# A change to a kernel

A Trainium2 kernel in raw Bass. Each change is traced through the code before it is run; then its result is given, and at the end why.

## The inputs

From the reference program:

~~~python
D_MODEL = 1024
BATCH = 1
SEQ = 512
DEPTH = 1
DEC_BATCH = 1
DEC_SEQ = 32
PAST_LEN = 1024
CHUNK = 64
EPS = 1e-6
N_MOD = 6
RWKV_HEAD_DIM = 64
RWKV_DIM = D_MODEL
RWKV_HEADS = RWKV_DIM // RWKV_HEAD_DIM
DECAY_LORA = 64
AAA_LORA = 64
GATE_LORA = 128
RWKV_PROJ = 3 * RWKV_DIM + DECAY_LORA + AAA_LORA + GATE_LORA
LN_X_EPS = 64e-5
GLA_HEADS = 4
GLA_DK_TOTAL = D_MODEL // 2
GLA_DV_TOTAL = D_MODEL
GLA_DK = GLA_DK_TOTAL // GLA_HEADS
GLA_DV = GLA_DV_TOTAL // GLA_HEADS
GLA_GATE_RANK = 16
GLA_GATE_NORM = 16.0
GLA_PROJ = 2 * GLA_DK_TOTAL + 2 * GLA_DV_TOTAL + GLA_GATE_RANK
GATE_PROJ = 2 * D_MODEL
IN_PROJ = RWKV_PROJ + GLA_PROJ + GATE_PROJ
N_GROUPS = 4
EXPERTS_PER_GROUP = 8
N_EXPERTS = N_GROUPS * EXPERTS_PER_GROUP
TOP_K = 2
EXPERT_FF = 512
kernel_name = 'hybrid_rwkv7_gla_hmoe_stream_step'
~~~

The reference program's inputs, by name, type and shape:

~~~text
x_prompt: float32 [1, 512, 1024]
x_sample: float32 [1, 32, 1024]
c_prompt: float32 [1, 1024]
c_sample: float32 [1, 1024]
state_rwkv_shift: float32 [1, 1, 1, 3328]
state_rwkv: float32 [1, 1, 16, 64, 64]
state_gla: float32 [1, 1, 4, 128, 256]
w_ada: float32 [1, 1024, 6144]
b_ada: float32 [1, 6144]
norm1_g: float32 [1, 1024]
w_in: float32 [1, 1024, 8464]
rwkv_mu: float32 [1, 3328]
rwkv_w0: float32 [1, 1024]
rwkv_decay_up: float32 [1, 64, 1024]
rwkv_a0: float32 [1, 1024]
rwkv_aaa_up: float32 [1, 64, 1024]
rwkv_gate_up: float32 [1, 128, 1024]
rwkv_k_k: float32 [1, 1024]
rwkv_k_a: float32 [1, 1024]
rwkv_r_k: float32 [1, 16, 64]
rwkv_ln_g: float32 [1, 1024]
rwkv_ln_b: float32 [1, 1024]
gla_alpha_up: float32 [1, 16, 512]
gla_alpha_b: float32 [1, 512]
gla_norm_g: float32 [1, 256]
w_branch_rwkv: float32 [1, 1024, 1024]
w_branch_gla: float32 [1, 1024, 1024]
w_out: float32 [1, 1024, 1024]
norm2_g: float32 [1, 1024]
router_group: float32 [1, 1024, 4]
router_expert: float32 [1, 1024, 32]
expert_w_gate: float32 [1, 32, 1024, 512]
expert_w_up: float32 [1, 32, 1024, 512]
expert_w_down: float32 [1, 32, 512, 1024]
final_norm_g: float32 [1024]
~~~

## The kernel

This version passes the check below. Parts that the changes do not touch are left out, as marked.

~~~python
from contextlib import ExitStack
import concourse.bass as bass
from concourse import mybir
F32 = mybir.dt.float32
U32 = mybir.dt.uint32
I32 = mybir.dt.int32
F32R = mybir.dt.float32r
ALU = mybir.AluOpType
ACT = mybir.ActivationFunctionType
AX = mybir.AxisListType
P = 128
D = 1024
# ... lines 13 to 32 left out
def build(nc, I, O):
    ctx = ExitStack()
    with ctx:
# ... lines 36 to 48 left out
        lower = ctx.enter_context(nc.sbuf_tensor("lower", [P, LOWER], F32))
# ... lines 50 to 79 left out
        def at_words(a, b):
            if b <= LOWER:
                return lower[:, a:b]
            if b <= upper["from"]:
                return upper["mid"][:, a - LOWER:b - LOWER]
            if a < upper["at"]:
                return upper["r"][:, a - upper["from"]:b - upper["from"]]
            if a >= upper["end_at"]:
                return upper["end"][:, a - upper["end_at"]:b - upper["end_at"]]
            return upper["f32"][:, a - upper["at"]:b - upper["at"]]
        psum = [ctx.enter_context(nc.psum_tensor(f"bank{i}", [P, 2, 512], F32)) for i in range(4)]
        def bank(n):
            return psum[n // 2][:, n % 2, :]
        class Region:
            def __init__(self, at, end=ARENA):
                self.at, self.end = at, end
            def take(self, *dims):
# ... lines 97 to 101 left out
                ap = at_words(self.at, self.at + n)
# ... lines 103 to 111 left out
        ident = keep.take(128)
# ... lines 113 to 145 left out
        p_flat = at_words(base - 1, base + RW_TILES * TP)
# ... lines 147 to 263 left out
        pool_step = sem("pool_step")
# ... lines 265 to 305 left out
        xa_set = sem("xa_set")
# ... lines 307 to 379 left out
        with nc.Block() as block:
# ... lines 381 to 414 left out
            def _(pool):
# ... lines 416 to 423 left out
                step(pool.memset(ident, 0.0))
                diagonal(ident, ALU.not_equal, 1.0, 128)
# ... lines 426 to 517 left out
                pool.tensor_copy(ari_first[:, :, P:192], id_w.unsqueeze(1).broadcast_to([P, 8, 64])).then_inc(fixed, 1)
# ... lines 519 to 676 left out
                        split(u + 1)
                    if u == XA_AT:
                        act.wait_ge(xa_mm, 1)
                        act.wait_ge(xa_set, 1)
                        for c in range(2):
                            nc.scalar.activation(xa[0:GATE_RANK, c * HALF:(c + 1) * HALF],
                                                 psum[3][32 * c:32 * c + GATE_RANK, c, 0:HALF], ACT.Copy
                                                 ).then_inc(xa_done, 1)
                    if 0 <= u - Z_AT < 5:
                        j, n = TILES[u - Z_AT]
                        act.wait_ge(z_min, j + 1)
                        nc.scalar.activation(ez[0:n, j, :], bank(6 + j % 2)[0:n, :], ACT.Abs).then_inc(z_abs, 1)
                    if u == Z_AT + 5:
                        for j, n in TILES:
                            act.wait_ge(z_abs, j + 1)
                            nc.scalar.activation(ez[0:n, j, :], ez[0:n, j, :], ACT.Exp, scale=-1.0).then_inc(z_exp, 1)
                    if u == Z_AT + 6:
                        for j, n in TILES:
                            act.wait_ge(z_exp, j + 1)
                            nc.scalar.activation(ez[0:n, j, :], ez[0:n, j, :], ACT.Ln, bias=1.0).then_inc(z_ln, 1)
                    if u == ADA_AT + 8:
                        summed(1)
                    if u == ADA_AT + 16:
                        summed(2)
                    if u == TANH_AT:
                        act.wait_ge(mixed, 2)
                        act.wait_ge(ones_row, 1)
                        nc.scalar.activation(low_rank[0:64, :], p_rw[0:64, 24, 0:T], ACT.Tanh).then_inc(tanh_done, 1)
                        nc.scalar.activation(a_low[0:64, :], p_rw[64:128, 24, 0:HALF], ACT.Copy).then_inc(tanh_done, 1)
                        nc.scalar.activation(p_rw[:, 25, 0:T], p_rw[:, 25, 0:T], ACT.Sigmoid).then_inc(tanh_done, 1)
                    for slot in (2 * u, 2 * u + 1):
                        gla_slot(slot)
                        prep_slot(slot)
                    if u == NU - 2:
                        act.wait_ge(w_split, NU)
                        act.wait_ge(lam_done, 2 * KD)
                        nc.scalar.activation(lam_c, lam[:, :, 0:64], ACT.Exp).then_inc(decays, 1)
                        nc.scalar.activation(lam_i, lam[:, :, 0:64], ACT.Exp, scale=-1.0).then_inc(decays, 1)
                    if u == NU - 1:
                        act.wait_ge(bon_mm, KD)
                        for c in range(2):
                            nc.scalar.activation(bon[c], psum[3][32 * c:32 * c + 16, c, 0:HALF], ACT.Copy
                                                 ).then_inc(bon_done, 1)
                    out(u, kind, f)
                act.wait_ge(bon_done, 2)
            @block.tensor
            def _(pe):
                mm = nc.tensor.matmul
                transpose = nc.tensor.transpose
                pe.wait_ge(consts_done, 1)
                def ada_sums(k, acc, w):
                    for b in range(4):
                        m = mm(acc[32 * b:32 * b + 32, :], c_t[:, k, :], w[:, b * 512:(b + 1) * 512], start=k == 0,
                               stop=k == KD - 1)
                    return m
                def ada_columns(hf, out):
                    pe.wait_ge(parts_done, hf + 1)
                    for q in range(4):
                        m = transpose(out[:, q * P:(q + 1) * P], parts[:, q * P:(q + 1) * P], ident)
                    m.then_inc(cols_tr, 1)
                pe.wait_ge(c_t_done, 1)
                def first_sums(ks):
                    for k in ks:
                        pe.wait_ge(ada_in[k], 16)
                        ada_sums(k, bank(0), w_ada_1[k]).then_inc(ada_mm, 1)
                first_sums(range(4))
                pe.wait_ge(small_in, 16 * 12)
                transpose(bank(2)[:, 0:NVEC], vrow[0:NVEC, :], ident[0:NVEC, 0:NVEC]).then_inc(vec_tr, 1)
                transpose(bank(3)[:, 0:48], b_rows[0:48, :], ident[0:48, 0:48]).then_inc(b_tr, 1)
                pe.wait_ge(xn_done, 5)
                for k in range(KD):
                    if k >= 2:
                        pe.wait_ge(x_t_done, k - 1)
                    for j in range(4):
                        t = transpose(bank(6 + k % 2)[:, j * P:(j + 1) * P], x_tok[:, j, k * P:(k + 1) * P], ident)
                    t.then_inc(x_tr, 1)
                    if k % 2:
                        first_sums([4 + k // 2])
                for k in range(KD):
                    t = transpose(bank(5)[:, k * DEC:(k + 1) * DEC], x_tok[0:DEC, 4, k * P:(k + 1) * P],
# ... lines 757 to 762 stand in the diff
                        pe.wait_ge(w_split, u + 1)
                        if u == 0:
                            pe.wait_ge(mod_done, 1)
                            pe.wait_ge(b_t_done, 1)
                        if u >= 2:
                            pe.wait_ge(proj_out, u - 1)
                    for k in range(4 * half, 4 * half + 4):
                        if u == 0:
                            pe.wait_ge(h_split, k + 1)
                        for w_part, h_part in ((w_high, h_high), (w_high, h_rest), (w_rest, h_high)):
                            for c in range(2):
                                m = mm(psum[s][:, c, 0:HALF], w_part[s][:, k, :], h_part[:, k, c * HALF:(c + 1) * HALF],
                                       start=k == 0 and w_part is w_high and h_part is h_high,
                                       stop=k == KD - 1 and w_part is w_rest)
                    if half:
                        m.then_inc(proj_mm, 1)
                def two_heads(rows, h):
                    return psum[3][rows, h // 2, (h % 2) * DV:(h % 2 + 1) * DV]
                def with_state(rows, st):
                    for h in range(NG):
                        m = mm(two_heads(rows, h), q_st[:, h, rows], st[:, h, :], start=False, stop=True,
                               skip_group_check=True)
                    return m
                def outer(rows):
                    for h in range(NG):
                        m = mm(psum[2][:, h // 2, (h % 2) * DV:(h % 2 + 1) * DV], k_tok[rows, h, :], v_tok[rows, h, :],
                               start=True, stop=True)
                    return m
                def gla_slot(slot):
                    for i, w, nc_, j in gla_step(slot):
                        n = TILES[i][1]
                        st = st_g[i // 4]
                        if j == 0:
                            pe.wait_ge(z_done, i + 1)
                            if i:
                                pe.wait_ge(g_state, 4 * i)
                            else:
                                pe.wait_ge(mod_done, 3)
                                pe.wait_ge(consts_done, 2)
                            for h in range(NG):
                                m = mm(bank(4)[:, h * P:h * P + w], z[i][0:n, h * P:(h + 1) * P], tri_g[0:n, 0:w],
                                       start=True, stop=True)
                            m.then_inc(gla_cum, 1)
                        if j == 3:
                            if i:
                                pe.wait_ge(y_g_out, 2 * i)
                            else:
                                pe.wait_ge(proj_out, 16)
                                pe.wait_ge(row_done, 1)
                                pe.wait_ge(pads, 4)
                            for q in range(8):
                                m = transpose(psum[3][0:w, q // 4, (q % 4) * P:(q % 4 + 1) * P],
                                              v_t[:, q, i * P:i * P + w], ident)
                            m.then_inc(v_tr, 1)
                            pe.wait_ge(gla_in, 3 * i + 3)
                            for h in range(NG):
                                m = mm(bank(5)[0:w, h * P:h * P + w], k_in[:, h, 0:w], q_in[:, h, 0:w], start=True,
                                       stop=True)
                            if nc_ == 2:
                                pe.wait_ge(gla_cross, 3 * i + 2)
                                for h in range(NG):
                                    m = mm(bank(5)[0:CH, h * P + CH:(h + 1) * P], k_x[:, h, :], q_in[:, h, CH:P],
                                           start=True, stop=True)
                            m.then_inc(att_mm, 1)
                            pe.wait_ge(e_done, 3 * i + 3)
                            for h in range(NG):
                                m = transpose(bank(4)[0:w, h * P:(h + 1) * P], k_end[:, h, 0:w], ident)
                            m.then_inc(k_tr, 1)
                        if j == 5:
                            pe.wait_ge(att_done, i + 1)
                            pe.wait_ge(v_tok_done, i + 1)
                            for h in range(NG):
                                mm(two_heads(slice(0, w), h), att[0:w, h, 0:w], v_tok[0:w, h, :], start=h % 2 == 0,
                                   stop=False, skip_group_check=True)
                            pe.wait_ge(q_st_done, i + 1)
                            if i == 0:
                                pe.wait_ge(st_g_zero, 1)
                            if i == 4:
                                pe.wait_ge(st_g_in, 16)
                            with_state(slice(0, w), st)
                            pe.wait_ge(k_tok_done, i + 1)
                            outer(slice(0, w)).then_inc(g_o, 1)
                        if j == 9:
                            pe.wait_ge(o_done, 4 * i + 4)
                            for q in range(8):
                                m = transpose(psum[3][:, q // 4, (q % 4) * P:(q % 4) * P + w],
                                              o_n[0:w, q // 2, (q % 2) * P:(q % 2 + 1) * P], ident[0:w, 0:w])
                            m.then_inc(o_tr, 1)
                def prep_slot(slot):
                    k, phase = prep_step(slot)
                    if phase == 0:
                        pe.wait_ge(lora_in, 64)
                        pe.wait_ge(tanh_done, 1)
                        if k:
                            pe.wait_ge(lam_done, 2 * k)
                        else:
                            pe.wait_ge(g_state, 20)
                        for j, n in TILES:
                            o = bank(4)[:, j * P:(j + 1) * P] if j < 4 else bank(5)[0:n, 0:P]
                            m = mm(o, low_rank[0:65, j * P:j * P + n], up_w[0:65, k * P:(k + 1) * P], start=True,
                                   stop=True)
                        m.then_inc(w_mm, 1)
                    if phase == 1:
                        pe.wait_ge(sig_done, 2 * k + 2)
                        pe.wait_ge(tanh_done, 2)
                        for c, p in ((0, slice(0, 64)), (1, slice(64, 128))):
                            m = mm(psum[2][:, c, 0:HALF], up_a[p, k * P:(k + 1) * P],
                                   p_rw[p, 24, HALF:T] if c else a_low[p], start=True, stop=True)
                        m.then_inc(a_mm, 1)
                    if phase == 3:
                        pe.wait_ge(a_done, k + 1)
                        pe.wait_ge(kk_sq, k + 1)
                        for c in range(2):
                            m = mm(psum[2][:, c, 0:HALF], blk, sq[:, c * HALF:(c + 1) * HALF], start=True, stop=True)
                        m.then_inc(kk_sum, 1)
                    if phase == 5:
                        pe.wait_ge(kk_clamped, k + 1)
                        for j in range(4):
                            mm(bank(4)[:, j * P:(j + 1) * P], sig[:, j * P:(j + 1) * P], tri_c, start=True, stop=True)
                        mm(bank(5)[:, 0:CH], sig[0:DEC, 512:640], tri_c[0:DEC, 0:CH], start=True, stop=True
                           ).then_inc(cum_mm, 1)
                    k = BONUS.get(slot)
                    if k is not None:
                        pe.wait_ge(rkr_done, k + 1)
                        pe.wait_ge(sel_rk_done, 2)
                        if k == 0:
                            pe.wait_ge(y_g_out, 10)
                        for c in range(2):
                            m = mm(psum[3][32 * c:32 * c + 16, c, 0:HALF], sel_rk[:, k, :], rkr[:, c * HALF:(c + 1) * HALF],
                                   start=k == 0, stop=k == KD - 1)
                        m.then_inc(bon_mm, 1)
                for u in range(NU):
                    if u == XA_AT:
                        pe.wait_ge(xa_in, 16)
                        pe.wait_ge(x_t_done, KD + 1)
                        for k in range(KD):
                            for c in range(2):
                                m = mm(psum[3][32 * c:32 * c + GATE_RANK, c, 0:HALF], xa_w[:, k, :],
                                       h_t[:, k, c * HALF:(c + 1) * HALF], start=k == 0, stop=k == KD - 1)
                        m.then_inc(xa_mm, 1)
                    if 0 <= u - Z_AT < 5:
                        j, n = TILES[u - Z_AT]
                        pe.wait_ge(xa_done, 2)
                        pe.wait_ge(alpha_in, 32)
                        if j >= 2:
                            pe.wait_ge(z_abs, j - 1)
                        mm(bank(6 + j % 2)[0:n, :], xa[0:33, j * P:j * P + n], alpha_up[0:33, :], start=True, stop=True
                           ).then_inc(z_mm, 1)
                    i = ada2_chunk(u)
                    if i is not None:
                        pe.wait_ge(ada2_in[i % 2], 16 * (i // 2) + 16)
                        if i == 8:
                            pe.wait_ge(z_abs, 5)
                        ada_sums(i % 8, bank(4 if i < 8 else 7), w_ada_2[i % 2]).then_inc(ada2_mm, 1)
                    if u == ADA_AT + 9:
                        ada_columns(1, bank(5))
                    if u == ADA_AT + 17:
                        pe.wait_ge(mod_done, 2)
                        ada_columns(2, bank(5))
                    if u == ROWS_AT:
                        pe.wait_ge(g2_done, 2)
                        pe.wait_ge(z_abs, 5)
                        for s in range(2):
                            m = transpose(bank(6)[0:48, s * P:(s + 1) * P], mod_t[:, :, s], ident)
                        m.then_inc(row_tr, 1)
                    for half in range(2):
                        gla_slot(2 * u + half)
                        prep_slot(2 * u + half)
                        project(u, half)
# ... lines 932 to 937 stand in the diff
                v.memset(c_t, 0.0).then_inc(v_step, 1)
                v.wait_ge(c_sig_done, 1)
                v.wait_ge(v_step, 1)
                ve.tensor_tensor(c_t[:, :, 0:2], c_raw.rearrange("p s k -> p k s"), c_sig.rearrange("p s k -> p k s"),
                                 ALU.mult).then_inc(c_t_done, 1)
                v.wait_ge(ssq_done, 5)
                for b, c in ((slice(0, P), slice(0, 4)), (slice(0, DEC), slice(4, 5))):
                    ve.tensor_scalar(rstd[b, c], ssq[b, c], 1.0 / D, EPS, ALU.mult, ALU.add).then_inc(ms_done, 1)
                v.wait_ge(std_done, 2)
                for b, c in ((slice(0, P), slice(0, 4)), (slice(0, DEC), slice(4, 5))):
                    ve.reciprocal(rstd[b, c], rstd[b, c]).then_inc(rstd_done, 1)
                v.wait_ge(rstd_done, 2)
                for j, n in TILES:
                    ve.tensor_scalar(x_tok[0:n, j, :], x_tok[0:n, j, :], rstd[0:n, j:j + 1], None, ALU.mult
                                     ).then_inc(xn_done, 1)
                v.wait_ge(vec_tr, 1)
                ve.tensor_copy(vec[:, 0:NVEC], bank(2)[:, 0:NVEC]).then_inc(vec_done, 1)
                v.wait_ge(b_tr, 1)
                ve.tensor_copy(b_t, bank(3)[:, 0:48]).then_inc(b_t_done, 1)
                v.wait_ge(vec_done, 1)
                ve.tensor_scalar(omka, vcols("ka"), -1.0, 1.0, ALU.mult, ALU.add).then_inc(omka_done, 1)
                v.memset(sel_rk, 0.0).then_inc(sel_rk_zero, 1)
                v.wait_ge(sel_rk_zero, 1)
                sel_flat = sel_rk.rearrange("p k n -> p (k n)")
                for h in range(2):
                    ve.tensor_copy(sel_flat[64 * h:64 * h + 64, h:h + 127:18], vcols("rk")[64 * h:64 * h + 64]
                                   ).then_inc(sel_rk_done, 1)
                for k in range(KD):
                    v.wait_ge(x_tr, k + 1)
                    ve.tensor_copy(h_t[:, k, 0:SEQ], bank(6 + k % 2)).then_inc(x_t_done, 1)
                v.wait_ge(x_tr, KD + 1)
                ve.tensor_copy(h_t[:, :, SEQ:T], bank(5)[:, 0:KD * DEC].rearrange("p (k t) -> p k t", t=DEC)
                               ).then_inc(x_t_done, 1)
                v.memset(h_t[:, :, T:TP], 0.0).then_inc(x_t_done, 1)
                def modulation(hf):
                    v.wait_ge(cols_tr, hf + 1)
                    if hf == 0:
                        v.wait_ge(b_t_done, 1)
                    n = slice(16 * hf, 16 * hf + 16)
                    ve.tensor_tensor(mod_t[:, n, :].rearrange("p (b q) s -> p q b s", q=4),
                                     (bank(1) if hf == 0 else bank(5)).rearrange("p (q b s) -> p q b s", q=4, b=4)[:, :, :, 0:2],
                                     b_t[:, n].rearrange("p (b q) -> p q b", q=4).unsqueeze(3).broadcast_to([P, 4, 4, 2]),
                                     ALU.add).then_inc(mod_done, 1)
                def split(u):
                    v.wait_ge(w_high_done, u + 1)
                    ve.tensor_tensor(w_rest[u % 2], w_slot[u % 2], w_high[u % 2].bitcast(F32), ALU.subtract
                                     ).then_inc(w_split, 1)
                split(0)
                modulation(0)
                v.wait_ge(mod_done, 1)
                for s in range(2):
                    ve.scalar_tensor_tensor(out=g1[:, :, s], in0=mod_t[:, 8:16, s], scalar=1.0, in1=vcols("norm1"),
                                            op0=ALU.add, op1=ALU.mult).then_inc(g1_done, 1)
                v.wait_ge(g1_done, 2)
                v.wait_ge(x_t_done, KD + 2)
                smp = h_t[:, :, SEQ:T]
                ve.tensor_tensor(smp, smp, g1[:, :, 1:2].broadcast_to([P, KD, DEC]), ALU.mult).then_inc(h_smp, 1)
                ve.tensor_scalar(h_t[:, 0, 0:SEQ], h_t[:, 0, 0:SEQ], g1[:, 0, 0:1], mod_t[:, 0, 0:1], ALU.mult, ALU.add
                                 ).then_inc(h_done, 1)
                v.wait_ge(h_smp, 1)
                ve.tensor_tensor(smp, smp, mod_t[:, 0:8, 1:2].broadcast_to([P, KD, DEC]), ALU.add).then_inc(h_smp, 1)
                for k in range(0, KD, 2):
                    if k + 2 < KD:
                        even = h_t[:, k + 2, 0:SEQ]
                        ve.tensor_scalar(even, even, g1[:, k + 2, 0:1], mod_t[:, k + 2, 0:1], ALU.mult, ALU.add
                                         ).then_inc(h_done, 1)
                    for n in (k, k + 1):
                        v.wait_ge(h_high_done, n + 1)
                        ve.tensor_tensor(h_rest[:, n, :], h_t[:, n, 0:T], h_high[:, n, :].bitcast(F32), ALU.subtract
                                         ).then_inc(h_split, 1)
                def mix(n, f):
                    v.wait_ge(proj_out, unit_of["rw", f] + 1)
                    if n == 0:
                        v.wait_ge(pads, 2)
                    if f == 8:
                        v.wait_ge(pads, 5)
                    if f == 1:
                        v.wait_ge(pads, 6)
                    if f == 17:
                        v.wait_ge(pads, 7)
                    ve.tensor_copy(ends[:, :, f:f + 1], p_rw[:, f, SEQ - 1:T:DEC].unsqueeze(2)).then_inc(ends_done, 1)
# ... lines 1019 to 1040 left out
                def gla_slot(slot):
                    for i, w, nc_, j in gla_step(slot):
                        t = slice(i * P, i * P + w)
                        if j == 0:
# ... lines 1045 to 1050 left out
                            ve.tensor_tensor(by_chunk(b_mid, w), b,
                                             b_end[:, :, 0:nc_].unsqueeze(3).broadcast_to([P, NG, nc_, CH]),
                                             ALU.subtract).then_inc(b_mid_done, 1)
                        if j == 1:
# ... lines 1055 to 1064 left out
                            ve.tensor_tensor(by_chunk(k_end, w), by_chunk(k_in, w),
                                             by_chunk(e_q, w)[:, :, :, CH - 1:CH].broadcast_to([P, NG, nc_, CH]), ALU.mult
                                             ).then_inc(gla_in, 1)
                            if nc_ == 2:
# ... lines 1069 to 1071 left out
                                ve.tensor_tensor(k_x, first_half, e_b[:, :, mid_decay:mid_decay + 1].broadcast_to(
                                    [P, NG, CH]), ALU.mult).then_inc(gla_cross, 1)
                                v.wait_ge(gla_cross, 3 * i + 1)
                                ve.tensor_tensor(first_half, first_half, e_b[:, :, P - 1:P].broadcast_to([P, NG, CH]),
                                                 ALU.mult).then_inc(gla_cross, 1)
                                v.wait_ge(gla_cross, 3 * i + 2)
                                ve.tensor_tensor(e_b[:, :, CH:P], e_b[:, :, CH:P], e_b[:, :, CH - 1:CH].broadcast_to(
                                    [P, NG, CH]), ALU.mult).then_inc(gla_cross, 1)
                        if j == 3:
# ... lines 1081 to 1083 left out
                            ve.tensor_tensor(att[0:w, :, 0:w], bank(5)[0:w].rearrange("s (h t) -> s h t", h=NG)[:, :, 0:w],
                                             tri_128[0:w, 0:w].unsqueeze(1).broadcast_to([w, NG, w]), ALU.mult
# ... lines 1086 to 1195 left out
        p_flat = at_words(base, base + RW_TILES * TP)
# ... lines 1197 to 1309 left out
        def recurrence_gpsimd(pool):
            def identity(b):
                pool.tensor_copy(ari[b][:, :, P:192], id_w.unsqueeze(1).broadcast_to([P, 8, CH])
# ... lines 1313 to 1338 left out
            def first_sum(c):
# ... lines 1340 to 1343 left out
                pool.tensor_tensor(pp[0][:, :, 32:CH], pt0, id32.unsqueeze(1).broadcast_to([P, 8, 32]), ALU.add
# ... lines 1345 to 1427 left out
        def recurrence_vector(v):
# ... lines 1429 to 1442 left out
            def masked(c, u):
# ... lines 1444 to 1448 left out
                nc.vector.tensor_tensor(z4[c % 2][:, 2 * u:2 * u + 2].rearrange("p q h n -> p h q n"),
                                        psum[u % 2].rearrange("p h (q n) -> p h q n", n=256)[:, :, :, 0:P],
                                        zmask.unsqueeze(1).unsqueeze(1).broadcast_to([P, 2, 2, P]), ALU.mult
                                        ).then_inc(z_out, 1)
            def first_powers(c):
# ... lines 1454 to 1456 left out
                nc.vector.tensor_tensor(pt0, one_bank(4, 32), up32c.unsqueeze(1).broadcast_to([P, 8, 32]), ALU.mult
# ... lines 1458 to 1502 left out
            def state(c):
# ... lines 1504 to 1511 left out
                nc.vector.tensor_tensor(s_out(c), s_out(c), lam_end[c % 2].unsqueeze(2).broadcast_to([P, 8, CH]),
# ... lines 1513 to 1564 left out
        def recurrence_tensor(pe):
            mm = nc.tensor.matmul
            transpose = nc.tensor.transpose
            def keys_by_queries(c, u):
# ... lines 1569 to 1580 left out
                for q in range(2):
                    j = 2 * u + q
                    for h, p in enumerate(HEADS):
                        w = (16 + j) * TP + c * CH - (CH if h == 0 else 0)
                        m = transpose(psum[s][:, h, 256 * q + 192:256 * q + 256], p_flat[p, w:w + P], ident[p, p])
# ... lines 1586 to 1695 left out
            def state_turned(s):
                for j in range(8):
                    m = transpose(psum[s][0:64, j // 4, (j % 4) * P:(j % 4 + 1) * P], s_h[s][:, j, :], ident)
# ... lines 1699 to 1705 left out
            for j in range(8):
                m = transpose(bank(7)[:, j * CH:(j + 1) * CH], st_rows_in[:, j, :], ident[0:64, 0:64])
# ... lines 1708 to 2006 left out
        def slots_found(v, r):
            for k in range(2):
                nc.vector.tensor_tensor(pos_oh[k], slot_iota.unsqueeze(1).broadcast_to([P, 5, P]),
                                        pos[k].unsqueeze(2).broadcast_to([P, 5, P]), ALU.is_equal
# ... lines 2011 to 2091 left out
        with nc.Block() as block:
# ... lines 2093 to 2442 left out
            def _(pe):
# ... lines 2444 to 2521 left out
                def kept_busy(n, over=5):
                    for _ in range(n):
                        mm(bank(over)[:, 0:256], ident, at_words(0, 2 * P), start=True, stop=True)
                def rows_turned(i):
                    j, n = ORDER[i]
                    pe.wait_ge(h2_done, i + 1)
                    for b in range(2):
# ... lines 2529 to 2532 left out
                        for q in range(4):
                            k = 4 * b + q
                            m = transpose(bank(b)[:, q * P:q * P + n], h2[i % 2][0:n, k * P:(k + 1) * P],
                                          ident[0:n, 0:n])
# ... lines 2537 to 2573 left out
                for i in range(2):
                    m = mm(ahead[:, (i + 1) * NE:3 * NE], ones, both[:, i:i + 1, :].broadcast_to([P, 2 - i, NE]),
# ... lines 2576 to 2587 left out
                kept_busy(3)
                rows_turned(4)
                kept_busy(2)
# ... lines 2591 to 2593 left out
                mm(ahead[:, 3 * NE:5 * NE], ones, both[:, 0:1, :].broadcast_to([P, 2, NE]), start=True, stop=False)
                for i in range(1, 3):
                    mm(ahead[:, 3 * NE:5 * NE], ones, both[:, i:i + 1, :].broadcast_to([P, 2, NE]), start=False, stop=False)
                mm(ahead[:, 4 * NE:5 * NE], ones, both[:, 3, :], start=False, stop=False)
                kept_busy(5)
# ... lines 2599 to 2601 left out
                kept_busy(4)
# ... lines 2603 to 2607 left out
                for k in range(2):
                    for j, n in TILES:
                        row = bank(6 + k)[:, j * P:(j + 1) * P] if j < 4 else bank(4)[:, k * DEC:(k + 1) * DEC]
                        m = mm(row, code[:, k, AT[j]:AT[j] + 1].broadcast_to([P, P]), ident[:, 0:n], start=True,
# ... lines 2612 to 2618 left out
                kept_busy(6, 1)
                def rows_turned(r, p):
# ... lines 2621 to 2625 left out
                    for h in range(2):
# ... lines 2627 to 2630 left out
                        for k in range(4):
                            m = nc.tensor.transpose(X_BANK[h][:, k * P:(k + 1) * P],
                                                    x_blk.rearrange("t (p k) -> t k p", k=KD)[:, 4 * h + k, :], ident)
# ... lines 2634 to 2657 left out
                def turned(r, e):
# ... lines 2659 to 2661 left out
                    for f in range(4):
                        m = nc.tensor.transpose(TURNED[:, f * P:(f + 1) * P],
                                                gu[e % 2].rearrange("t (p k) -> t k p", p=P)[:, f, :], ident)
# ... lines 2665 to 2720 left out
                def tile_so_far(r, j):
                    pe.wait_ge(moe_added, r * ADDS + ADDS)
                    pe.sem_inc(held, 1)
                    for b in range(2):
                        nc.tensor.matmul(psum[LAST_BANKS[j]][:, b, :], ident, x2[:, j, b * 512:(b + 1) * 512],
# ... lines 2726 to 2738 left out
                def a_round(r):
# ... lines 2740 to 2746 left out
                    if first(r):
                        kept_busy(2, 1)
# ... lines 2749 to 2778 left out
            def _(v):
# ... lines 2780 to 2887 left out
                def chosen(tiles):
# ... lines 2889 to 2892 left out
                    in_turn(ve.tensor_tensor(goh[:, t], iota_e[:, 0:4].unsqueeze(1).broadcast_to([P, n, 4]),
                                          gid[:, t].unsqueeze(2).broadcast_to([P, n, 4]), ALU.is_equal))
                    in_turn(ve.tensor_scalar(others[:, t], goh[:, t], -1.0, 3.0e38, ALU.add, ALU.mult))
                    by_group = lg[:, t].rearrange("p j (g e) -> p j g e", g=NGR)
                    in_turn(ve.tensor_tensor(by_group, by_group,
                                          others[:, t].unsqueeze(3).broadcast_to([P, n, NGR, EPG]), ALU.add))
# ... lines 2899 to 2902 left out
                    if 1 in tiles:
                        in_turn(ve.tensor_tensor(eid[:, :, t], eid[:, :, t],
                                              valid[:, t].unsqueeze(1).broadcast_to([P, 2, n]), ALU.mult))
                    for k in range(2):
                        ve.tensor_tensor(oh[k][:, t], iota_e.unsqueeze(1).broadcast_to([P, n, NE]),
                                         eid[:, k, t].unsqueeze(2).broadcast_to([P, n, NE]), ALU.is_equal
# ... lines 2909 to 2912 left out
                def rows_of(t, n):
                    for k in range(2):
                        ve.tensor_tensor(slot_rhs[k][:, t], oh[k][:, t],
                                         rows[k][:, t].unsqueeze(2).broadcast_to([P, n, NE]), ALU.mult
# ... lines 2917 to 2921 left out
                def placed(t, n):
                    ve.tensor_tensor(pos_oh_both[:, :, t],
                                     slot_iota.unsqueeze(1).unsqueeze(1).broadcast_to([P, 2, n, P]),
                                     pos_both[:, :, t].unsqueeze(3).broadcast_to([P, 2, n, P]), ALU.is_equal
# ... lines 2926 to 3008 left out
                ve.tensor_tensor(pexp, g8[:, :, 0:4], top_g[:, :, 0:1].broadcast_to([P, 5, 4]), ALU.subtract
# ... lines 3010 to 3019 left out
                for k in range(2):
                    ve.tensor_tensor(w_rhs[k], oh[k], wgt[k].unsqueeze(2).broadcast_to([P, 5, NE]), ALU.mult
# ... lines 3022 to 3170 left out
~~~

## The check

Each version is built for the chip and then run in the instruction-level simulator with its race detector on. The run must end, and the outputs must be finite and agree with the reference within bounds. A version can fail by a data race, a semaphore race, a deadlock, NaN or inf, wrong values, a read of memory that it has not written, or a refusal by the build. The simulator fills memory that was never written with NaN and refuses most reads of bytes that still belong to an earlier tile. The race detector takes semaphore waits and drains, with what follows from them, as order. Queue order serves between TensorE's matmuls and transposes, except in the row-tile case below; on another engine it does not order a compute instruction's write after an earlier compute instruction's read, whatever the distance. It also counts as data races, when nothing orders them, two engines on one PSUM bank and 32-partition quadrant, reads included; two matmuls from different row tiles of one tiling mode into one bank and quadrant; and two Pool instructions in which different Q7 cores both read or both write the same 16 partitions, the cores being counted from each operand's start partition. A wait on an engine's compute instruction covers its earlier compute instructions. Most reads of SBUF or PSUM bytes last written under another tensor's name are refused, padding included.

## Change 1, to the kernel above

~~~diff
--- before.py
+++ after.py
@@ -757,6 +757,11 @@
                                   ident[0:DEC, 0:DEC])
                 t.then_inc(x_tr, 1)
                 ada_columns(0, bank(1))
+                def kept_busy(n, over):
+                    for _ in range(n):
+                        mm(bank(over)[:, 0:256].rearrange("p (a n) -> p a n", a=2), ident,
+                           ident.unsqueeze(1).broadcast_to([P, 2, P]), start=True, stop=True)
+                kept_busy(12, 4)
                 def project(u, half):
                     s = u % 2
                     if half == 0:
@@ -932,6 +937,7 @@
                 pe.wait_ge(ends_done, 26)
                 pe.wait_ge(lam_done, 2 * KD)
                 transpose(bank(4)[0:52, 0:128], ends.rearrange("p s n -> p (s n)"), ident).then_inc(ends_tr, 1)
+                kept_busy(3, 5)
             @block.vector
             def _(v):
                 ve = nc.vector
~~~

### Trace

1. The diff, hunk by hunk.
   - Hunk 1, first block's TensorE stream: defines `kept_busy(n, over)` and calls `kept_busy(12, 4)` after `ada_columns(0, bank(1))`. That is twelve matmuls into columns 0:256 of bank 4 (`psum[2][:, 0, :]`), with `ident` as both operands and no semaphore.
   - Hunk 2, end of the same stream: `kept_busy(3, 5)` after the `ends` transpose. That is three matmuls into columns 0:256 of bank 5, with no semaphore.

2. Operands. `ident` is `keep.take(128)`, [128,128] fp32. `ident.unsqueeze(1).broadcast_to([P, 2, P])` gives [128,2,128], so 256 moving columns. The output view "p (a n) -> p a n" with a=2 is also [128,2,128], 1024 bytes inside one 2 KiB bank. The Trainium skill's PSUM page allows one matmul up to 512 fp32 in one bank. Both operands are fp32 in SBUF, K is 128 and M is 128. The second block already uses zero-step moving operands such as `both[:, 0:1, :].broadcast_to([P, 2, NE])`. Legality holds.

3. Who writes `ident` before the first new read? Pool runs `step(pool.memset(ident, 0.0))` and `diagonal(ident, ...)`, and PE starts with `pe.wait_ge(consts_done, 1)`. The line carrying that increment is left out, but the transposes into banks 2, 3, 6, 7, 5 and 1 read all of `ident` under that same wait. The new read adds no bytes and comes later on the same queue.

4. Is bank 4 in use by another engine at the first call? Printed PE work before it writes banks 0, 2, 3, 6, 7, 5 and 1. Printed DVE reads there touch bank 2 (`vec`), bank 3 (`b_t`), 6/7 and 5 (`h_t`), and bank 1 in `modulation(0)`. Could an early ScalarE scratch output sit in bank 4? If it came from the sum of squares, `pe.wait_ge(xn_done, 5)` covers it: `xn_done` follows `rstd_done`, then `std_done`, then `ssq_done` 5. Other left-out early ScalarE lines cannot be checked.

5. Later users of bank 4. `ada_sums(i % 8, bank(4 ...))` starts with `start=k == 0`. Its four outputs at partitions 0, 32, 64, 96 are column tiles over full K, so no different row tiles meet. `gla_slot` j==0 writes `bank(4)[:, h*P:h*P+w]` with `start=True`; j==3 transposes into it, and phases 0 and 5 use `start=True`. None adds to the filler. The set bits and identity values left in columns 0:256 are cleared or overwritten at the next group's start. Readers wait on increments such as `ada2_mm`, `gla_cum`, `k_tr`, `w_mm` or `cum_mm`, all of later PE instructions, which cover the twelve earlier ones.

6. Does the filler break an open group? At that point `first_sums` has accumulated in bank 0, and bank 1 holds transposes about to be read. The filler's clear covers bank 4 alone. `project(0, 0)` opens `psum[0]` afterwards. No group is open in bank 4.

7. Tail call, bank 5. Its last uses under the name `bank(5)`, by value:
   - `ada_columns(2, bank(5))` is read by `modulation(2)`; PE waits `mod_done` 3 at GLA i=0.
   - GLA scores in bank 5 are consumed before `g_state` 20, waited at prep k=0.
   - Prep k=7, phase 0 writes `bank(5)[0:n, 0:P]`, with `sig_done` 16 waited in phase 1.
   - Phase 5 writes `bank(5)[:, 0:CH]`, with `cum_mm` at 8.

   Does `lam_done` 16 cover the read of that last sum? The reader is left out. However, phase 0 for k=1 waits `lam_done` 2 and then overwrites both bank 4 and bank 5, so two increments per k must release both banks. With KD=8 the count is 16, and `pe.wait_ge(lam_done, 2 * KD)` stands just before the transpose. The filler's writes are ordered after the last read.

8. The DVE or ScalarE consumer of `ends_tr` may run during the filler. It reads bank 4, rows 0:52, while the filler writes bank 5. Different banks do not collide, and `ends_tr` is attached to the transpose itself.

9. The filler ends without a semaphore, just before the block closes. Could the next stage meet it? PE writes there follow in queue order, and the skill's TensorE page says matmuls complete in program order. A reader of bank 5 needs a later PE increment, which covers the filler. Its SBUF read is only `ident`, which stays in `keep` and is still an operand in `state_turned`. A non-PE write into bank 5 at the recurrence's start would be exposed only if the block end did not drain; none is printed.

10. No wait or increment value changes, so no cycle or new semaphore match arises. The riskiest access is the closing write to bank 5, held behind its reader by `pe.wait_ge(lam_done, 2 * KD)`. The forecast is a pass, with small doubt left for unprinted users of banks 4 and 5.

Verdict before the run: it passes the check (chance of passing: 92 in 100).

### Result

The version passed the check. It also gave the right result on a Trainium2 chip.

## Why change 1 passed

A near version failed with a data race:

~~~text
RaceCondition: Single-core race (core 0)
READ(lower) without proper synchronization with prior op WRITE(lower) which is Pool instruction #13, but this READ is only synchronized with Pool instructions through #7.
Prior Instruction I-253 :  PL Memset wait:S[xa_set]>=1 out=[dt.float32@lower_set+128:[[22336, 128], [1, 128]]] mode=Const constant=1065353216  update:S[pool_step]++1
Current Instruction I-1319 :  PE Matmult out=[dt.float32@bank2_set:[[1024, 128], [1, 256]]] in=[dt.float32@lower_set:[[22336, 128], [1, 256]], dt.float32@lower_set:[[22336, 128], [1, 128]]] start_tensor_calc=True stop_tensor_calc=True tile_size=(128, 128) tile_position=(0, 0) 
~~~

From that version to this one:

~~~diff
--- before.py
+++ after.py
@@ -760,5 +760,6 @@
                 def kept_busy(n, over):
                     for _ in range(n):
-                        mm(bank(over)[:, 0:256], ident, at_words(0, 2 * P), start=True, stop=True)
+                        mm(bank(over)[:, 0:256].rearrange("p (a n) -> p a n", a=2), ident,
+                           ident.unsqueeze(1).broadcast_to([P, 2, P]), start=True, stop=True)
                 kept_busy(12, 4)
                 def project(u, half):
~~~

The easiest place to break is the filler's moving operand. The call `kept_busy(12, 4)` runs when the Pool order known to PE comes from `pe.wait_ge(consts_done, 1)`. `ident.unsqueeze(1).broadcast_to([P, 2, P])` supplies 256 columns by reading the 128 words of `ident` twice, so every byte read is one the full-width transposes already use under that wait.

The near version used `at_words(0, 2 * P)`, which is `lower[:, 0:256]`. In the message, the matmul reads `lower_set` with 256 elements from offset 0, while the 128-element `ident` operand also starts at offset 0. The Pool Memset writes 128 elements at `lower_set+128`, the upper half of that read. It is Pool instruction #13, and the read is synchronized only through #7. The output, `bank2_set` at offset 0, is bank 4, which likely makes this the first filler call.

The deciding rule comes from the check and the message: a cross-engine read needs a wait that covers the writer. The second block's `kept_busy` has the same wide read, but stands in a later block.

For the closing call, `pe.wait_ge(lam_done, 2 * KD)` precedes the writes into bank 5.

The trace in hindsight. The forecast was right. Step 3 decided it: the added read covers only `ident`, already guarded by `consts_done` 1. One claim there is false: "the transposes into banks 2, 3, 6, 7, 5 and 1 read all of `ident`". Those into banks 2, 3 and 5 use `ident[0:NVEC, 0:NVEC]`, `ident[0:48, 0:48]` and `ident[0:DEC, 0:DEC]`; only those into 6, 7 and 1 read all of it, which still suffices. Steps 4, 7 and 9 rested partly on left-out readers of banks 4 and 5 and on the block's end. The simulator pass settles those doubts for the check; the chip run shows a right result, not an ordering. Step 10 names the bank 5 write as riskiest, whereas the near failure lay in the moving read.

To carry over. When filler matmuls are added early in a kernel, compare the full extent of each operand, not only its start, with the writes that the engine's earlier waits cover. A broadcast of ready words gives width without reading later-written neighbours.
